# A change to a kernel

A Trainium2 kernel in Tile. Each change is traced through the code before it is run; then its result is given, and at the end why.

## The inputs

From the reference program:

~~~python
D_MODEL = 1024
BATCH = 1
SEQ = 1024
DEPTH = 1
GRID_W = 64
CTX_LEN = 256
D_BRANCH = D_MODEL // 2
NA_HEAD_DIM = 64
NA_HEADS = D_BRANCH // NA_HEAD_DIM
WIN_ROWS = 8
WIN_COLS = 16
Q_COLS = 16
BAND_COLS = min(Q_COLS + WIN_COLS, GRID_W)
SHORT_CONV_W = 3
CONF_CONV_W = 31
N_BRANCH = 3
EPS = 1e-6
NEG_INF = -1e30
A_Q = 0 * D_BRANCH
A_K = 1 * D_BRANCH
A_V = 2 * D_BRANCH
A_Z = 3 * D_BRANCH
B_B = 4 * D_BRANCH
B_C = 5 * D_BRANCH
B_V = 6 * D_BRANCH
B_Z = 7 * D_BRANCH
C_GLU = 8 * D_BRANCH
C_Z = 10 * D_BRANCH
GATES = 11 * D_BRANCH
D_IN = GATES + N_BRANCH * D_MODEL
kernel_name = 'hybrid_na_shortconv_conformer_dit'
_drawn_inputs = setup_inputs
def setup_inputs(seed: int = 0) -> dict:
    key = jax.random.key(seed)
    ks = jax.random.split(key, 20)
    def nrm(k, shape, scale):
        return jax.random.normal(k, shape, jnp.float32) * scale
    return {
        'x': nrm(ks[0], (BATCH, SEQ, D_MODEL), 1.0),
        'c': nrm(ks[1], (BATCH, D_MODEL), 1.0),
        'ctx': nrm(ks[2], (BATCH, CTX_LEN, D_MODEL), 1.0),
        'c_ctx': nrm(ks[3], (D_MODEL,), 1.0),
        'norm_g': 1.0 + nrm(ks[4], (DEPTH, D_MODEL), 0.05),
        'w_ada': nrm(ks[5], (DEPTH, D_MODEL, 3 * D_MODEL), D_MODEL ** -0.5),
        'b_ada': nrm(ks[6], (DEPTH, 3 * D_MODEL), 0.02),
        'w_in': nrm(ks[7], (DEPTH, D_MODEL, D_IN), D_MODEL ** -0.5),
        'q_norm_g': 1.0 + nrm(ks[8], (DEPTH, NA_HEAD_DIM), 0.05),
        'k_norm_g': 1.0 + nrm(ks[9], (DEPTH, NA_HEAD_DIM), 0.05),
        'rpb': nrm(ks[10], (DEPTH, NA_HEADS, 2 * WIN_ROWS - 1, 2 * WIN_COLS - 1), 0.1),
        'conv_short_w': nrm(ks[11], (DEPTH, SHORT_CONV_W, D_BRANCH), SHORT_CONV_W ** -0.5),
        'conv_conf_w': nrm(ks[12], (DEPTH, CONF_CONV_W, D_BRANCH), CONF_CONV_W ** -0.5),
        'conv_conf_b': nrm(ks[13], (DEPTH, D_BRANCH), 0.02),
        'ln_conf_g': 1.0 + nrm(ks[14], (DEPTH, D_BRANCH), 0.05),
        'ln_conf_b': nrm(ks[15], (DEPTH, D_BRANCH), 0.02),
        'w_out_a': nrm(ks[16], (DEPTH, D_BRANCH, D_MODEL), D_BRANCH ** -0.5),
        'w_out_b': nrm(ks[17], (DEPTH, D_BRANCH, D_MODEL), D_BRANCH ** -0.5),
        'w_out_c': nrm(ks[18], (DEPTH, D_BRANCH, D_MODEL), D_BRANCH ** -0.5),
        'w_o': nrm(ks[19], (DEPTH, D_MODEL, D_MODEL), D_MODEL ** -0.5),
    }
def setup_inputs(seed=0):
    import zlib
    import numpy as np
    out = dict(_drawn_inputs(seed))
    spreads = {}
    factors = {'ctx': 3.369,
     'q_norm_g': 8.0,
     'k_norm_g': 8.0,
     'rpb': 49.503,
     'conv_conf_b': 8.0,
     'ln_conf_g': 7.172,
     'ln_conf_b': 27.228}
    for name, (base, spread) in spreads.items():
        noise = np.random.default_rng([zlib.crc32(name.encode()), seed]).standard_normal(out[name].shape)
        drawn = base * np.exp(spread * noise) if base else spread * noise
        out[name] = __import__('jax').numpy.asarray(drawn.astype(out[name].dtype))
    for name, factor in factors.items():
        out[name] = (out[name] * factor).astype(out[name].dtype)
    return out
~~~

## The kernel

This version passes the check below. Parts that the changes do not touch are left out, as marked.

~~~python
from contextlib import ExitStack
import concourse.bass as bass
import concourse.tile as tile
from concourse import mybir
from concourse._compat import with_exitstack
from concourse.masks import make_identity
F32 = mybir.dt.float32
F32R = mybir.dt.float32r
BF16 = mybir.dt.bfloat16
AF = mybir.ActivationFunctionType
ALU = mybir.AluOpType
AX = mybir.AxisListType
PSUM = bass.MemoryType.PSUM
DRAM = bass.MemoryType.DRAM
P = 128
D = 1024
KT = 8
S = 1024
L = 256
EPS = 1e-6
HD = 64
IMG_W = 48
TYPE_OFF = (0, 288, 672)
MASK_N = 960
QB = 8
SPAN = 384
KINDS = ((TYPE_OFF[1], 3, 0, 0), (TYPE_OFF[0], 2, 0, SPAN), (TYPE_OFF[2] + 96, 2, 1, SPAN + 256))
# ... lines 28 to 43 stand in the diff
    nc = tc.nc
    pe, act, dve, pool = nc.tensor, nc.scalar, nc.vector, nc.gpsimd
    cst = ctx.enter_context(tc.tile_pool(name="cst", bufs=1))
    hp_pool = ctx.enter_context(tc.tile_pool(name="hT", bufs=1, reuse_waits="tile"))
    edge = ctx.enter_context(tc.tile_pool(name="edge", bufs=1, side="right"))
    edge.tile([P, 32], F32, name="edge")
    rp = ctx.enter_context(tc.tile_pool(name="rp", bufs=6, side="right"))
    wctx = ExitStack()
    wp = wctx.enter_context(tc.tile_pool(name="w", bufs=9, side="right"))
    dram = ctx.enter_context(tc.tile_pool(name="dram", bufs=1, space=DRAM))
    mctx = ExitStack()
    ps_m = mctx.enter_context(tc.tile_pool(name="ps_m", bufs=2, space=PSUM))
    ps_q = mctx.enter_context(tc.tile_pool(name="ps_q", bufs=1, space=PSUM))
    small = cst.tile([P, 56], F32, name="pad0")
    ident = cst.tile([P, P], F32, name="ident")
    make_identity(nc, ident)
    half_neg = cst.tile([P, 8], F32, name="half_neg")
    pool.memset(half_neg, -0.5)
    def const(src, shape, name):
        t = cst.tile(shape, F32, name=name)
        nc.sync.dma_start(t, src)
        return t
    def rsqrt_mean(dst, ss, n, k):
        pool.tensor_scalar(out=dst, in0=ss, scalar1=1.0 / n, scalar2=EPS, op0=ALU.mult, op1=ALU.add)
        state["pow"] = pool.tensor_tensor(out=dst, in0=dst, in1=half_neg[:, :k], op=ALU.pow)
    def split_chunk(src, n, lo_eng, raw=None):
        wp = state["wp"]
        if raw is None:
            raw = wp.tile([P, 384], F32, tag="wr", name="wr", bufs=3)
            nc.sync.dma_start(raw[:, :n], src)
        hi = wp.tile([P, 384], F32R, tag="wh", name="wh")
        act.copy(hi[:, :n], raw[:, :n])
        lo = wp.tile([P, 384], F32R, tag="wl", name="wl")
        lo_eng.tensor_tensor(out=lo[:, :n], in0=raw[:, :n], in1=hi[:, :n].bitcast(F32), op=ALU.subtract)
        return hi, lo
    def load_w(src, kts, lo_eng):
        parts = []
        for k0 in range(0, kts, 3):
            n = min(3, kts - k0)
            hi, lo = split_chunk(src[:, k0 * P : (k0 + n) * P], n * P, lo_eng)
# ... lines 84 to 86 left out
    def mm3(ps, terms):
        n = len(terms)
        for i, (ah, al, bh, bl) in enumerate(terms):
# ... lines 90 to 105 left out
    B512 = [slice(0, 512), slice(512, 1024)]
# ... lines 107 to 124 left out
    def lead(n):
        kind, i, _ = plan[n]
        return {"bz": BZ, "b_start": CG, "gate": GT, "b_end": BG, "cz": CZ, "za": ZA}[kind] + i
    state = {"wp": wp}
    qg8 = cst.tile([P, 1], F32, name="qg8")
    kgn = cst.tile([P, 1], F32, name="kgn")
    def qkv(hp, w=None, cts=None, first=(), mid=None):
# ... lines 132 to 136 left out
        def image(ts):
            for t in ts:
                sl = slice(t * P, (t + 1) * P)
                if t < len(first):
                    ps = first[t]
# ... lines 142 to 145 left out
                raw = a1.tile([P, 384], F32, tag="raw", name="raw", bufs=3)
                act.copy(raw, ps[:, :384])
                norm(raw[:, :256], tm, 4)
                nc.scalar.dma_start(vd[hp][sl, :], raw[:, 256:])
                tms.append(tm)
                if t % 4 == 3:
# ... lines 152 to 154 left out
                    for i in range(4):
                        pe.transpose(out=v[:, 2 * i : 2 * i + 2], in_=tms[i][:, :P], identity=ident)
                    act.activation(qT[:, :, hf * HD : hf * HD + HD], ps.rearrange("p (j n) -> p j n", j=8), AF.Identity, scale=qg8)
                    ps = ps_q.tile([P, 512], F32, tag="q", name="psk")
                    v = ps.rearrange("p (j r c) -> p r j c", j=8, r=8, c=8)
                    for i in range(4):
                        pe.transpose(out=v[:, 2 * i : 2 * i + 2], in_=tms[i][:, P:], identity=ident)
                    act.activation(kT[:, :, hf * HD : hf * HD + HD], ps.rearrange("p (j n) -> p j n", j=8), AF.Identity, scale=kgn)
                    tms.clear()
        def values():
            vb = a1.tile([P, 8, P], F32, tag="vb", name="vb")
            vsrc = vd[hp].rearrange("(r j c) d -> j r c d", r=16, j=8, c=8)
            for j in range(8):
                state["vb"] = nc.sync.dma_start(vb[:, j, :], vsrc[j])
            return vb
        def context():
            if not state["vc"]:
                a1.tile([P, 2 * L], F32R, tag="cht", name="cht", bufs=4)
            state["vc"] = 1
# ... lines 174 to 190 left out
            for t in range(2):
                tm = a1.tile([P, 256], F32, tag="tm", name="tmc", bufs=5)
                raw = a1.tile([P, 384], F32, tag="raw", name="rawc", bufs=3)
                act.copy(raw[:, :256], pc[t][:, :256])
                norm(raw[:, :P], tm[:, :P], 2)
                pe.transpose(out=pst_[:, t * P : (t + 1) * P], in_=tm[:, :P], identity=ident)
                raws.append(raw)
            state["kc"] = state["pow"], state["red"], state["sq"]
            act.activation(kcT, pst_[:, :L], AF.Identity, scale=kgn)
            for t, raw in enumerate(raws):
                for h in range(2):
                    hs = slice(h * HD, h * HD + HD)
                    hi, lo = vc[h][:, t, hs], vc[h][:, t, HD - h * HD : P - h * HD]
                    src = raw[:, P + h * HD : P + h * HD + HD]
                    act.copy(hi, src)
                    with tc.issue_after(state["kc"][0].ins):
                        pool.tensor_tensor(out=lo, in0=src, in1=hi.bitcast(F32), op=ALU.subtract)
# ... lines 208 to 217 left out
        state[hp] = (qT, kT, kcT, vb, vc)
    def norm(ps, dst, n):
        sq = a1.tile([P, 256], F32, tag="sqh", name="sqh", bufs=1)
        state["sq"] = act.activation(sq[:, : n * HD], ps, AF.Square)
        ss = cst.tile([P, 4], F32, tag="ssh", name="ssh", bufs=3)
        state["red"] = dve.tensor_reduce(out=ss[:, :n], in_=sq[:, : n * HD].rearrange("p (h d) -> p h d", d=HD), axis=AX.X, op=ALU.add)
        rsqrt_mean(ss[:, :n], ss[:, :n], HD, n)
        dve.tensor_tensor(out=dst.rearrange("p (h d) -> p h d", d=HD), in0=ps.rearrange("p (h d) -> p h d", d=HD),
                          in1=ss[:, :n].rearrange("p (h o) -> p h o", o=1).broadcast_to([P, n, HD]), op=ALU.mult)
# ... lines 227 to 229 left out
        return hlf[o][k][:, part, sl.start - o * 512 : sl.stop - o * 512]
    chd = dram.tile([KT, P, 2 * L], F32, name="chd")
    def tmp(name="tmp"):
        return rp.tile([P, 512], F32, tag="tmp", name=name)
    mkd = dram.tile([2, P, MASK_N], F32, name="mkd")
    rpd = dram.tile([8, HD, 16, IMG_W], F32, name="rpd")
    def eight_columns():
        nc.sync.dma_start(mkd.rearrange("w (h c) n -> h w (c n)", c=8), mask.rearrange("h (r w c) n -> (h r) w (c n)", w=2, c=8))
        nc.sync.dma_start(rpd.rearrange("a (r c) k m -> (a r) (c k m)", c=8),
# ... lines 239 to 247 stand in the diff
    def glu_steps(i, load, bank):
        sg = []
        w = load(wz[CGL + i])
        for b in range(2):
            ps = bank("gps")
            mm3(ps, [(w[k][0], w[k][1], hcols(0, k, B512[b]), hcols(1, k, B512[b])) for k in range(KT)])
            t = tmp("flt")
            act.activation(t, ps, AF.Tanh, scale=0.5)
            sg.append(t)
        yield
        w = load(wz[CA + i])
        for b in range(2):
            ps = bank("aps")
            mm3(ps, [(w[k][0], w[k][1], hcols(0, k, B512[b]), hcols(1, k, B512[b])) for k in range(KT)])
            dve.scalar_tensor_tensor(out=sg[b], in0=sg[b], scalar=1.0, in1=ps, op0=ALU.add, op1=ALU.mult)
            nc.sync.dma_start(ud[i][:, B512[b]], sg[b])
    with tc.tile_pool(name="st", bufs=1) as st, tc.tile_pool(name="ps_t", bufs=1, space=PSUM) as pst:
        zr = rp.tile([P, 512], F32R, tag="tmp", name="zr")
        dve.tensor_copy(zr, half_neg[:, 0:1].broadcast_to([P, 512]))
        warm = pst.tile([P, 512], F32, tag="t", name="warm", bufs=NT)
        for i in range(WARM):
            pe.matmul(warm, zr[:, :P], zr, start=True, stop=True)
        def row4k(name, dt=F32):
            return st.tile([P, D], dt, tag="row", name=name, bufs=ROWS)
        def four(t):
            return t.rearrange("p (a b n) -> p a b n", a=2, b=2)
# ... lines 274 to 334 stand in the diff
        dx = small[:, 36:52].rearrange("p (k j) -> p k j", j=2)
# ... lines 336 to 354 stand in the diff
                o, sl = first[t][:, :384], slice(t * P, t * P + P)
                pe.matmul(o, hcols(0, k, sl), w0[k][0], start=k == 0, stop=False)
                pe.matmul(o, hcols(0, k, sl), w0[k][1], start=False, stop=False)
                pe.matmul(o, hcols(1, k, sl), w0[k][0], start=False, stop=k == KT - 1)
        gated = []
        def load_rows(src, quarters=None):
            if quarters:
                hi, lo = ([t[:, i] for t in quarters[2 * n : 2 * n + 2] for i in range(2)] for n in range(2))
            else:
                hi, lo = ([t[:, o : o + 256] for o in range(0, D, 256)] for t in (row4k("ghi", F32R), row4k("glo", F32R)))
# ... lines 365 to 371 stand in the diff
        def second(k):
            hlf[1].append(hp_pool.tile([P, 2, 512], F32R, tag=f"hb{k}", name=f"hb{k}"))
            modulated(k, x1, 0, hcols(0, k, slice(512, 768)), hcols(1, k, slice(512, 768)))
            outer(k, (4, 5))
        for k in range(KT):
            raw = tmp("wraw")[:, :384]
            nc.sync.dma_start(raw, wqkv[0, :, k * 384 : k * 384 + 384])
            if k:
                wa.append(load_w_ada(k))
                image_ada(k)
            w0.append([wp.tile([P, 384], F32R, tag=t, name=t) for t in ("wh", "wl")])
            act.copy(w0[k][0], raw)
            with tc.issue_after(state["ada"].ins):
# ... lines 385 to 405 stand in the diff
        dve.tensor_scalar(out=kgn, in0=kg_t, scalar1=-1.0, scalar2=None, op0=ALU.mult)
# ... lines 407 to 420 stand in the diff
                c = two(row4k("ch0", F32R))
                for i in range(2):
                    modulated(k + i, xc, 1, c[:, i, :L], c[:, i, L:], dve, pool)
                state["chd"] = nc.sync.dma_start(chd[k : k + 2].rearrange("k p n -> p k n"), c.bitcast(F32))
                ch0.append(c)
        def middle():
            g = glu_steps(0, lambda src: gated.pop() if gated else load_rows(src), lambda name: pst.tile([P, 512], F32, tag="k", name=name, bufs=3))
            for c in (0, 1, 0):
                context_h() if c else next(g, None)
            with tc.issue_after(state["rows"].ins):
                eight_columns()
        w1raw = []
        for k in range(0, RAW1, 2):
            r = row4k("w1raw")
            nc.sync.dma_start(r[:, :768], wqkv[1, :, k * 384 : k * 384 + 768])
            w1raw += [r[:, :384], r[:, 384:768]]
        qkv(0, w0, ch0, first, middle)
        w1 = [split_chunk(wqkv[1, :, k * 384 : k * 384 + 384], 384, (dve, pool)[k % 2], w1raw[k] if k < RAW1 else None)
              for k in range(KT)]
    with tc.tile_pool(name="at", bufs=1, reuse_waits="tile") as at, \
            tc.tile_pool(name="ps_s", bufs=1, space=PSUM) as ps_s, \
            tc.tile_pool(name="ps_p", bufs=2, space=PSUM) as ps_p:
        mk = at.tile([P, 768], BF16, name="mk")
        o = 0
        for src, j, w, _ in KINDS:
            mt_ = tmp("mt_")
            nc.sync.dma_start(mt_[:, : j * 96], mkd[w, :, src : src + j * 96])
            act.copy(mk[:, o : o + j * 96], mt_[:, : j * 96])
            o += j * 96
        biases = []
        for h in range(2):
            t = at.tile([P, SPAN + 512], F32, name=f"bias{h}")
            with tc.issue_after(state["kc"][0].ins):
# ... lines 454 to 456 left out
        for h in range(2):
            t = at.tile([P, QB, P], F32R, name=f"qlz{h}")
            with tc.issue_after(state["kc"][0].ins):
# ... lines 460 to 462 left out
        def stacks(hp, h):
            qT, kT, kcT, vb, vc = state[hp]
# ... lines 465 to 471 left out
            act.copy(qd[hs], qT[hs])
            act.copy(qd[os], qT[hs])
            dve.tensor_tensor(out=ql[hs], in0=qT[hs], in1=qd[hs].bitcast(F32), op=ALU.subtract)
            act.copy(kc[hs], kcT[hs])
            dve.tensor_tensor(out=kc[os], in0=kcT[hs], in1=kc[hs].bitcast(F32), op=ALU.subtract)
            act.copy(ks[hs], kT[hs])
            dve.tensor_tensor(out=ks[os], in0=kT[hs], in1=ks[hs].bitcast(F32), op=ALU.subtract)
            act.copy(vs[:, :, hs], vb[:, :, hs])
            pool.tensor_tensor(out=vs[:, :, os], in0=vb[:, :, hs], in1=vs[:, :, hs].bitcast(F32), op=ALU.subtract)
            return qd, ql, ks, kc, vs, vc[h]
        def bias_of(head):
            t = biases[head % 2]
            for r0 in (0, 6):
# ... lines 485 to 487 left out
                for hf in range(2):
                    hs = slice(hf * HD, hf * HD + HD)
                    o = 0
                    for (_, j, _, to), m in zip(KINDS, FIRST_COL):
# ... lines 492 to 499 left out
        def scores(b0, qd, ql, ks, kc, bias):
            sc = ps_s.tile([P, 2, L], F32, tag="sc", name="sc")
            mn = cst.tile([P, 8], F32, tag="mn", name="mn", bufs=4)
            pts = []
            for i in range(2):
                pe.matmul(sc[:, i], qd[:, b0 + i], kc, start=True, stop=False)
                pe.matmul(sc[:, i], ql[:, b0 + i], kc, start=False, stop=True)
            dve.tensor_reduce(out=mn[:, 0:2], in_=sc, axis=AX.X, op=ALU.min)
            for i in range(2):
# ... lines 509 to 515 left out
                pt = at.tile([P, SPAN + L], F32, tag="pt", name="pt", bufs=4)
                pl, pc = pt[:, SPAN - n : SPAN], pt[:, SPAN:]
                dve.tensor_tensor_reduce(pl, sl[:, :n], bias[:, o : o + n], 1.0, mn[:, i : i + 1], ALU.add, ALU.min, mn[:, 2 + i : 3 + i])
                e = act.activation(pc, sc[:, i], AF.Exp, bias=mn[:, 2 + i : 3 + i], scale=-1.0, accum_out=mn[:, 4 + 2 * i : 5 + 2 * i])
                act.activation(pl, pl, AF.Exp, bias=mn[:, 2 + i : 3 + i], scale=-1.0, accum_out=mn[:, 5 + 2 * i : 6 + 2 * i])
                pts.append((pt, n))
            state.setdefault("exp", e)
            dve.tensor_reduce(out=mn[:, 0:2], in_=mn[:, 4:8].rearrange("p (i a) -> p i a", a=2), axis=AX.X, op=ALU.add)
            dve.reciprocal(out=mn[:, 0:2], in_=mn[:, 0:2])
            for i, (pt, n) in enumerate(pts):
                dve.tensor_scalar(out=pt[:, SPAN - n :], in0=pt[:, SPAN - n :], scalar1=mn[:, i : i + 1], scalar2=None, op0=ALU.mult)
            return pts
        def turned(srcs, hi, lo, dims):
            pp = ps_p.tile([P, 512], F32, tag="pp", name="pp")
            for c, src in enumerate(srcs):
                pe.transpose(out=pp[:, c * P : c * P + P], in_=src, identity=ident)
            v = pp[:, : len(srcs) * P].rearrange("p (c n) -> p c n", c=dims)
            act.copy(hi, v)
            dve.tensor_tensor(out=lo, in0=v, in1=hi.bitcast(F32), op=ALU.subtract)
        def attend(hp):
            ya = at.tile([P, 16, 64], F32, tag="ya", name="ya", bufs=1)
            for h in range(2):
                bias = bias_of(2 * hp + h)
                with tc.issue_after(state["exp"].ins) if hp == 0 and h else ExitStack():
# ... lines 540 to 542 left out
                for half in range(2):
                    q0, k0 = 4 * half, 3 * half
                    py = ps_s.tile([P, 512], F32, tag="py", name="py")
                    sent = []
                    def weigh(w, s0, s1, o, last=False):
                        for part in phl:
                            state["py"] = pe.matmul(py[:, o * P : (o + s1 - s0) * P], w, part[:, s0:s1].rearrange("p s n -> p (s n)"),
                                                    start=not sent, stop=last and part is phl[1], skip_group_check=True)
# ... lines 551 to 556 left out
                    for b0 in (q0, q0 + 2):
                        pts = scores(b0, qd, ql, ks, kc, bias)
                        for i, (pt, n) in enumerate(pts):
# ... lines 560 to 563 left out
                            turned([pt[:, SPAN - n + c * P : SPAN - n + c * P + P] for c in range(j1 - j0)], *view, j1 - j0)
                        r0 = 12 + b0 - q0
                        view = [t[:, 12:].rearrange("p (t q) n -> p t q n", t=2)[:, :, b0 - q0 : b0 - q0 + 2].rearrange("p t q n -> p t (q n)") for t in phl]
                        turned([pt[:, SPAN + t * P : SPAN + t * P + P] for t in range(2) for pt, _ in pts], *view, 2)
# ... lines 568 to 583 left out
        def quarter_part(part, n, w, ps):
# ... lines 585 to 590 left out
            kind, i, _ = plan[n]
# ... lines 592 to 661 left out
        eng.tensor_tensor(out=lo, in0=src, in1=hi.bitcast(F32), op=ALU.subtract)
    def sub(eng, dst, a, b):
        eng.tensor_tensor(out=dst, in0=a, in1=b, op=ALU.subtract)
# ... lines 665 to 687 left out
    for src in (early[0], early_s[1]):
# ... lines 689 to 704 left out
    def conv_steps():
        for i in range(4):
# ... lines 707 to 711 left out
            for j in range(31):
                src = u[:, j : j + S]
# ... lines 714 to 724 left out
        for _ in range(n):
            next(conv, None)
    def wsplit(src, eng):
        hi = wq.tile([P, 512], F32R, tag="wh", name="wh", bufs=8)
# ... lines 729 to 750 left out
    def group(ct0, ct1, use0, use1, raw=None, sums=None, wa=None, wf=None, n=None):
        p1 = s512("p1", "hs", 4)
        if not raw:
            raw = []
# ... lines 755 to 815 left out
        hi, lo = of("yb", name), of("yb", name)
# ... lines 817 to 821 left out
        hi, lo = (of(("ya1", "ya0")[i // 2], "ya") for _ in range(2))
# ... lines 823 to 849 left out
    def last_two(cts, uses):
        raw, sums = [], []
# ... lines 852 to 922 left out
    def silu_out(dst):
        def use(b, t):
            o = tmp("silu")
            act.activation(o, t, AF.Silu)
            nc.sync.dma_start(dst[:, B512[b]], o)
        return use
    def b_start(n, i):
# ... lines 930 to 933 left out
        def meet(b, t):
            if b == 0 and b not in held and n not in c11d:
                c = tmp("c11")
                act.copy(c, t)
                t = c
            if b in held:
                pool.tensor_tensor(out=u[:, 1 + b * 512 : 513 + b * 512], in0=held[b], in1=t, op=ALU.mult)
# ... lines 941 to 945 left out
    def b_end(n, i, g, u):
        y = sp.tile([P, S], F32, tag="y", name="by", bufs=2)
        act.activation(y, u[:, 0:S], AF.Identity, scale=cs_t[:, i, 0:1])
        for j in (1, 2):
            dve.scalar_tensor_tensor(out=y, in0=u[:, j : j + S], scalar=cs_t[:, i, j : j + 1], in1=y, op0=ALU.mult, op1=ALU.add)
        def last(b, t):
            z = ev("zb")
            nc.sync.dma_start(z, zbd[i][:, B512[b]])
            (pool if b or n in c11d else dve).tensor_tensor(out=z, in0=t, in1=z, op=ALU.mult)
            pool.tensor_tensor(out=z, in0=z, in1=y[:, B512[b]], op=ALU.mult)
            nc.sync.dma_start(ysd[i][:, B512[b]], z)
        run(BG + i, GT + g, last, gate_out(g), n=ahead_n(n))
    for n, (kind, i, j) in enumerate(plan):
# ... lines 959 to 965 left out
        else:
            ct, dst = {"bz": (BZ, zbd), "za": (ZA, zad), "cz": (CZ, zcd)}[kind]
            if n == 0:
                kw.update(raw=early, sums=early_s, wa=ahead[0], wf=ahead[1])
            run(ct + i, ct + j, silu_out(dst[i]), silu_out(dst[j]), **kw)
    next(open_.pop(), None)
# ... lines 972 to 987 left out
    act.copy(onesr, ones)
    def loaded(src, name, t=None):
        t = big(name) if t is None else t
        nc.sync.dma_start(t, src)
        return t
    mt = [None] * KT
    M11, M21, M22, MT1, MT2, MT3, MT4, t4 = ([None] * 4 for _ in range(8))
    def halves(t):
        return t[:, :512], t[:, 512:]
    def part(blocks, j, kind, src):
        blocks[j] = halves(of(kind, "mb"))
        split(*blocks[j], src, dve)
    def merge(br, ys, beside=lambda dm, b: None):
        for dm in range(KT):
# ... lines 1002 to 1005 left out
            for b in range(2):
                sl = B512[b]
                ps = ps_x.tile([P, 512], F32, tag="x", name="ops") if dm or br != 1 else ps_l.tile([P, 512], F32, tag="l", name="ops")
                mm3(ps, [(w[k][0], w[k][1], ys[k][0][:, sl], ys[k][1][:, sl]) for k in range(4)])
                if br == 1:
                    dve.scalar_tensor_tensor(out=mt[dm][:, sl], in0=gs[:, sl], scalar=1.0, in1=ps, op0=ALU.add, op1=ALU.mult)
                else:
                    dve.scalar_tensor_tensor(out=ps, in0=gs[:, sl], scalar=1.0, in1=ps, op0=ALU.add, op1=ALU.mult)
# ... lines 1014 to 1018 left out
    def blocks(dm, b, ps):
        j = dm % 4
        t1, m12 = halves(mt[j])
        if b == 0:
            first_half[dm] = ps
            part((M11, M21)[dm // 4], j, ("ya0", "cv")[dm // 4], ps)
            if dm < 4:
                act.copy(t1, ps)
            return
        ps0 = first_half[dm]
        if dm < 4:
            act.copy(m12, ps)
            sub(dve, ps0, ps, t1)
            part(MT1, j, "ya1", ps0)
            act.copy(t1, ps0)
        else:
# ... lines 1035 to 1038 left out
            act.copy(t1, ps)
# ... lines 1040 to 1043 left out
    gate = cst.tile([P, KT], F32, name="gate")
    def ltmp(name):
        return bp.tile([P, 512], F32, tag="ltmp", name=name, bufs=2)
    def col_sums(src_fn, res):
        for b in range(2):
# ... lines 1049 to 1053 left out
            for i in range(4):
# ... lines 1055 to 1059 left out
                if i:
                    total(*ready.pop(0))
                yield
            total(*ready.pop(0))
            res.append(ps)
    def square(i, b):
        t = ltmp("sq")
        act.activation(t, cv[i][:, B512[b]], AF.Square)
        return t
    def norm_steps():
        sums = []
        yield from col_sums(lambda i, b: cv[i][:, B512[b]], sums)
        for b in range(2):
            for i in range(4):
                dve.scalar_tensor_tensor(out=cv[i][:, B512[b]], in0=sums[b], scalar=-1.0 / 512, in1=cv[i][:, B512[b]], op0=ALU.mult, op1=ALU.add)
# ... lines 1075 to 1081 stand in the diff
                dve.tensor_tensor_reduce(j[:, :P], sums[b][:, t * P : (t + 1) * P], ident, 1.0, 0.0, ALU.mult, ALU.add,
                                         var[:, b * 4 + t : b * 4 + t + 1])
            yield
        yield
        yield
        rsqrt_mean(var, var, 512, KT)
        for _ in range(3):
            yield
        rstd = []
        diags = []
        for b in range(2):
            j = ltmp("diag")
            for t in range(4):
                dve.tensor_scalar(out=j[:, t * P : t * P + P], in0=ident, scalar1=var[:, b * 4 + t : b * 4 + t + 1], scalar2=None, op0=ALU.mult)
            diags.append(j)
        for _ in range(4):
# ... lines 1098 to 1103 left out
        for i in range(4):
            z = loaded(zcd[i], "zcin")
            yh, yl_ = (of("yb", n) for n in ("ych", "ycl"))
            for b in range(2):
                c = cv[i][:, B512[b]]
                dve.tensor_tensor(out=c, in0=rstd[b], in1=c, op=ALU.mult)
                act.activation(c, c, AF.Silu, bias=lnb_t[:, i : i + 1], scale=lng_t[:, i : i + 1])
                yield
                pool.tensor_tensor(out=z[:, B512[b]], in0=z[:, B512[b]], in1=c, op=ALU.mult)
                split(yh[:, B512[b]], yl_[:, B512[b]], z[:, B512[b]], dve)
                yield
            yc_s.append((yh, yl_))
    def gate_steps():
        cr = big("cr")
        nc.sync.dma_start(cr, crow[0:1, :].broadcast_to([P, D]))
        crs = big("crs")
        act.activation(crs, cr, AF.Silu)
        for k in range(KT):
            gw = big("gw")
            nc.sync.dma_start(gw, w_ada[2, k])
            yield
            dve.tensor_tensor_reduce(gw, gw, crs, 1.0, 0.0, ALU.mult, ALU.add, gate[:, k : k + 1])
        dve.tensor_tensor(out=gate, in0=gate, in1=b_t[:, 16:24], op=ALU.add)
        dve.tensor_scalar(out=gate, in0=gate, scalar1=0.5, scalar2=None, op0=ALU.mult)
# ... lines 1128 to 1135 left out
    def beside_b(dm, b):
# ... lines 1137 to 1140 left out
        for _ in range(3 if dm > 1 else 0):
# ... lines 1142 to 1144 left out
    def beside_a(dm, b):
        for _ in range(2):
# ... lines 1147 to 1149 left out
    for _ in steps:
        pass
    for _ in gsteps:
        pass
    merge(2, yc_s)
    def m_splits(j):
        with tc.issue_after(state["fin"].ins):
            t2, t3 = halves(mt[j])
            for blk, src in ((MT2, t2), (MT3, t3), (MT4, t4[j])):
                blk[j] = halves(hp_pool.tile([P, S], F32R, tag=f"ha{j}", name="mb") if blk is MT4 else of("yb", "mb"))
                ps = ps_l.tile([P, 512], F32, tag="l", name="copy")
                act.copy(ps, src)
# ... lines 1162 to 1164 left out
    def w_sum(name, a, b, op):
        state["ws"] = state.get("ws", 0) + 1
        t = bp.tile([P, 512], F32, tag=("lnh", "lnl")[state["ws"] % 2], name=name, bufs=3)
# ... lines 1168 to 1176 left out
    def put(dm, b, ps, base):
        o = tmp("o")
        dve.scalar_tensor_tensor(out=o, in0=ps, scalar=gate[:, dm : dm + 1], in1=base, op0=ALU.mult, op1=ALU.add)
        nc.sync.dma_start(out[dm, :, B512[b]], o)
    held = [None] * 4
    def fin_first(n):
# ... lines 1183 to 1186 left out
        state["fin"] = act.copy(p1, a)
# ... lines 1188 to 1194 left out
        nc.sync.dma_start(xr, xT[2 * n][:, B512[0]])
        product(a, w12, M21, False, True)
        put(2 * n, 0, a, xr)
    def fin_rest(n):
        p1, v = held[n]
        a11, a12, a21, a22 = w_rows(n)
        x0, x1 = big("xr"), big("xr")
        nc.sync.dma_start(x0[:, B512[1]], xT[2 * n][:, B512[1]])
# ... lines 1203 to 1216 left out
        for i, (x_, b, t) in enumerate(((x0, 1, g), (x1, 1, g), (x1, 0, f))):
            dm = 2 * n + (i > 0)
            dve.scalar_tensor_tensor(out=x_[:, B512[b]], in0=t, scalar=gate[:, dm : dm + 1], in1=x_[:, B512[b]], op0=ALU.mult, op1=ALU.add)
        if e is not None:
            put(2 * n, 1, e, x0[:, B512[1]])
# ... lines 1222 to 1224 left out
        put(2 * n + 1, 1, d, x1[:, B512[1]])
        if e is None:
            put(2 * n, 1, corner(), x0[:, B512[1]])
        product(d, wsplit(a22, dve), MT4, False, True)
        put(2 * n + 1, 0, d, x1[:, B512[0]])
# ... lines 1230 to 1232 left out
    for j, ns in enumerate(((0, 1), (2,), (2, 3), (3,))):
# ... lines 1234 to 1238 left out
def _mask():
    import numpy as np
    m = np.zeros((2, P, MASK_N), np.float32)
    for hf in range(2):
        for ty, cb in enumerate((0, 1, 3)):
# ... lines 1244 to 1246 left out
            rs = np.clip(r - 4, 0, 8)
# ... lines 1248 to 1256 left out
def arrays(i):
# ... lines 1258 to 1260 left out
    w_in, w_ada = a["w_in"][0], a["w_ada"][0]
    x = a["x"][0]
    rp = np.pad(a["rpb"][0], ((0, 0), (4, 5), (8, 9)))
    sh, sr, sc = rp.strides
# ... lines 1265 to 1297 left out
def kernel(**inputs):
    from concourse.bass_utils import run_bass_kernel_spmd
    import numpy as np
    ins = arrays(inputs)
# ... lines 1302 to 1304 left out
~~~

## The check

Each version is built for the chip and then run in the instruction-level simulator with its race detector on. The run must end, and the outputs must be finite and agree with the reference within bounds. A version can fail by a data race, a semaphore race, a deadlock, NaN or inf, wrong values, a read of memory that it has not written, or a refusal by the build. The simulator fills memory that was never written with NaN and refuses most reads of bytes that still belong to an earlier tile. Tile gives a tile its slot at its first write; tiles of one tag take their slots in the order in which the code first writes them, while other ready work may be reordered; a deadlock over slots is found when the kernel is built.

## Change 1, to the kernel above

~~~diff
--- before.py
+++ after.py
@@ -28,16 +28,16 @@
 FIRST_COL = (0, 8, 0)
 BIAS_AT = (SPAN, 0, SPAN + 256)
 SLOTS = 20
-WARM = 10
+WARM = 4
+BETWEEN = 2
 NT = 2
 ROWS = 15
 LAG = 3
 EARLY = 6
 BEHIND = 4
 RAW1 = 6
-GATED = 6
+GATED = 7
 CTX_AT = (8, 3, 3, 3)
-CTX_ROWS = {5: 4, 4: 5, 3: 6, 2: 7, 1: 7, 0: 7}
 @with_exitstack
 def tile_hybrid(ctx: ExitStack, tc, x, xT, cx, cond, crow, ng, w_ada, b_ada, wqkv, wz,
                 wout, wo, qg, kg, rpbs, mask, cs, cf, cfb, lng, lnb, out):
@@ -239,9 +239,8 @@
                           rpbs.rearrange("a (r w c) k m -> w (a r) (c k m)", w=2, c=8)[0])
     a1ctx = ExitStack()
     a1 = a1ctx.enter_context(tc.tile_pool(name="a1", bufs=1))
-    A_t = cst.tile([P, KT, 2], F32, name="A_t")
+    AB = cst.tile([P, 2, KT, 2], F32, name="AB")
     state["vc"] = 0
-    B_t = cst.tile([P, KT, 2], F32, name="B_t")
     def glu(i):
         for _ in glu_steps(i, lambda src: load_w(src, KT, pool), lambda name: ps_m.tile([P, 512], F32, tag="m", name=name)):
             pass
@@ -274,61 +273,70 @@
         def two(t):
             return t.rearrange("p (a n) -> p a n", a=2)
         cond_t = const(cond, [P, KT, 2], "cond_t")
-        cst.tile([P, KT, 2], F32, name="sig")
+        ab = cst.tile([P, 2, KT, 2], F32, name="ab")
         act.activation(cond_t, cond_t, AF.Silu)
-        def silu_rows(i):
+        def silu_rows(i, banks=None):
             r = st.tile([P, D], F32, name=("sc", "sc1")[i])
             for h in range(2):
-                ps = pst.tile([P, 512], F32, tag="t", name="c_ps", bufs=NT)
+                ps = banks[h] if banks else pst.tile([P, 512], F32, tag="t", name="c_ps", bufs=NT)
                 for k in range(4):
-                    pe.transpose(out=ps[:, k * P : k * P + P], in_=cond_t[:, 4 * h + k, i : i + 1].broadcast_to([P, P]), identity=ident)
-                if i:
-                    act.copy(r[:, B512[h]], ps)
-                else:
-                    dve.tensor_copy(r[:, B512[h]], ps)
+                    state["c_ps"] = pe.transpose(out=ps[:, k * P : k * P + P], in_=cond_t[:, 4 * h + k, i : i + 1].broadcast_to([P, P]), identity=ident)
+                with tc.issue_after(state["sq0"].ins) if i else ExitStack():
+                    if i or h:
+                        act.copy(r[:, B512[h]], ps)
+                    else:
+                        dve.tensor_copy(r[:, B512[h]], ps)
             return four(r)
-        def load_w_ada(k):
+        def load_w_ada(k, js=(0, 1)):
             ws = []
-            for j in (1, 0):
+            for j in js:
                 w = four(hp_pool.tile([P, D], F32, tag=f"hb{7 - 2 * k - j}", name="wada") if 2 * k + j < EARLY else row4k("wada"))
-                nc.sync.dma_start(w, four(w_ada[j, k]))
+                nc.sync.dma_start(w, four(w_ada[1 - j, k]))
                 ws.append(w)
             return ws
         def load_x(src, t, x_):
             nc.sync.dma_start(x_, four(src[t * P : (t + 1) * P, :]))
             return x_
-        def normed(xt, eng=dve):
+        def normed(xt, eng=dve, behind=None):
             sq = st.tile([P, 2, 2, 256], BF16, tag="sq", name="sq")
             n = state["x"] = state.get("x", -1) + 1
             ss, rs = small[:, n : n + 1], small[:, 10 + n : 11 + n]
-            act.activation(sq, xt, AF.Square, accum_out=ss)
+            state["xsq"] = act.activation(sq, xt, AF.Square, accum_out=ss)
             rsqrt_mean(rs, ss, D, 1)
-            if eng is act:
-                act.activation(xt, xt, AF.Identity, scale=rs)
-            else:
-                eng.tensor_scalar(out=xt, in0=xt, scalar1=rs, scalar2=None, op0=ALU.mult)
+            with tc.issue_after(state[behind].ins) if behind else ExitStack():
+                if eng is act:
+                    state["xs"] = act.activation(xt, xt, AF.Identity, scale=rs)
+                else:
+                    eng.tensor_scalar(out=xt, in0=xt, scalar1=rs, scalar2=None, op0=ALU.mult)
             return xt
         def modulated(k, tiles, i, hi, lo, on=act, sub=dve):
             n = len(tiles) * P
             pt = pst.tile([P, 512], F32, tag="t", name="xT_ps", bufs=NT)
             for j, xt in enumerate(tiles):
-                pe.transpose(out=pt[:, j * P : (j + 1) * P], in_=xt[:, k // 4, k % 4 // 2, k % 2 * P : k % 2 * P + P], identity=ident)
-            a, b = A_t[:, k, i : i + 1], B_t[:, k, i : i + 1]
+                ins = pe.transpose(out=pt[:, j * P : (j + 1) * P], in_=xt[:, k // 4, k % 4 // 2, k % 2 * P : k % 2 * P + P], identity=ident)
+                if k == 0 and tiles is x0:
+                    with tc.issue_after(ins.ins):
+                        busy(BETWEEN)
+            a, b = AB[:, i, k, 0:1], AB[:, i, k, 1:2]
             act.activation(hi, pt[:, :n], AF.Identity, bias=b, scale=a)
             xh = st.tile([P, 512], F32, tag="xh", name="xh", bufs=3)
             if on is act:
-                act.activation(xh[:, :n], pt[:, :n], AF.Identity, bias=b, scale=a)
+                ins = act.activation(xh[:, :n], pt[:, :n], AF.Identity, bias=b, scale=a)
+                if n == 512:
+                    state["xh"] = ins
             else:
                 dve.tensor_scalar(out=xh[:, :n], in0=pt[:, :n], scalar1=a, scalar2=b, op0=ALU.mult, op1=ALU.add)
             sub.tensor_tensor(out=lo, in0=xh[:, :n], in1=hi.bitcast(F32), op=ALU.subtract)
         sc = silu_rows(0)
         ng_t = const(ng, [P, KT], "ng_t")
         b_t = const(b_ada, [P, 24], "b_t")
-        b1 = cst.tile([P, KT], F32, name="b1")
-        pool.tensor_scalar(out=b1, in0=b_t[:, 8:16], scalar1=1.0, scalar2=None, op0=ALU.add)
+        pool.tensor_copy(ab[:, 0, :, 1:2], b_t[:, :8].rearrange("p (k o) -> p k o", o=1))
+        pool.tensor_scalar(out=ab[:, 0, :, 0:1], in0=b_t[:, 8:16].rearrange("p (k o) -> p k o", o=1), scalar1=1.0, scalar2=None, op0=ALU.add)
+        pool.tensor_copy(ab[:, 1, :, 0:1], ng_t.rearrange("p (k o) -> p k o", o=1))
+        pool.memset(ab[:, 1, :, 1:2], 1.0)
+        wa = [load_w_ada(0, (0,))]
         x0 = [load_x(x, t, four(a1.tile([P, D], F32, tag=("qT", "kT", "vb")[t], name="xt")) if t < 3 else four(row4k("xt"))) for t in range(4)]
-        wa = [load_w_ada(0)]
-        scx = silu_rows(1)
+        wa[0] += load_w_ada(0, (1,))
         first = [ps_m.tile([P, 512], F32, tag="m", name="ps") for t in range(2)]
         first += [pst.tile([P, 512], F32, tag="k", name="ps", bufs=3) for t in range(3)]
         first.append(ps_q.tile([P, 512], F32, tag="q", name="ps"))
@@ -336,19 +344,31 @@
         w0 = []
         def image_ada(k):
             junk = st.tile([P, 2, 2, 256], BF16, tag="junk", name="junk", bufs=1)
-            da = small[:, 20 + 2 * k : 22 + 2 * k]
             for j in range(2):
-                dve.scalar_tensor_tensor(out=junk, in0=wa[k][j], scalar=1.0, in1=sc, op0=ALU.mult, op1=ALU.mult,
-                                         accum_out=da[:, j : j + 1])
-            dve.tensor_scalar(out=A_t[:, k, 0:1], in0=da[:, 0:1], scalar1=b1[:, k : k + 1], scalar2=ng_t[:, k : k + 1], op0=ALU.add, op1=ALU.mult)
-            state["ada"] = dve.tensor_scalar(out=B_t[:, k, 0:1], in0=da[:, 1:2], scalar1=b_t[:, k : k + 1], scalar2=None, op0=ALU.add)
+                d, t = small[:, 20 + 2 * k + j : 21 + 2 * k + j], AB[:, 0, k, j : j + 1]
+                state["ada"] = dve.scalar_tensor_tensor(out=junk, in0=wa[k][j], scalar=1.0, in1=sc, op0=ALU.mult, op1=ALU.mult, accum_out=d)
+                state[f"ada{j}"] = dve.tensor_scalar(out=t, in0=d, scalar1=ab[:, 0, k, j : j + 1], scalar2=None if j else ab[:, 1, k, 0:1],
+                                  op0=ALU.add, **({} if j else {"op1": ALU.mult}))
         def ctx_ada(i):
             k, j = i // 2, i % 2
+            if i < EARLY:
+                w = four(row4k("wada"))
+                nc.sync.dma_start(w, four(w_ada[1 - j, k]))
+            else:
+                w = wa[k][j]
             junk = st.tile([P, 2, 2, 256], BF16, tag="junk", name="junk", bufs=1)
-            dve.scalar_tensor_tensor(out=junk, in0=wa[k][j], scalar=1.0, in1=scx, op0=ALU.mult, op1=ALU.mult, accum_out=dx[:, k, j : j + 1])
+            dve.scalar_tensor_tensor(out=junk, in0=w, scalar=1.0, in1=scx, op0=ALU.mult, op1=ALU.mult, accum_out=dx[:, k, j : j + 1])
+        def busy(n):
+            for _ in range(n):
+                pe.matmul(first[0], zr[:, :P], zr, start=True, stop=True)
+        with tc.issue_after(state["c_ps"].ins):
+            busy(2 * WARM)
         image_ada(0)
-        for xt in x0:
-            normed(xt)
+        for n, xt in enumerate(x0):
+            normed(xt, behind=f"ada{n // 3}")
+        state["sq0"] = state["xsq"]
+        with tc.issue_after(state["c_ps"].ins):
+            scx = silu_rows(1, first[4:])
         x1 = []
         def outer(k, ts):
             for t in ts:
@@ -365,7 +385,8 @@
             for o in range(4):
                 raw = wp.tile([P, 384], F32, tag="wr", name="wr", bufs=3)
                 state["rows"] = nc.sync.dma_start(raw[:, :256], src[:, o * 256 : o * 256 + 256])
-                act.copy(hi[o], raw[:, :256])
+                with tc.issue_after(state["xs"].ins):
+                    act.copy(hi[o], raw[:, :256])
                 dve.tensor_tensor(out=lo[o], in0=raw[:, :256], in1=hi[o].bitcast(F32), op=ALU.subtract)
             return [(hi[k // 2][:, k % 2 * P : k % 2 * P + P], lo[k // 2][:, k % 2 * P : k % 2 * P + P]) for k in range(KT)]
         hlf.append([])
@@ -385,21 +406,17 @@
                 dve.tensor_tensor(out=w0[k][1], in0=raw, in1=w0[k][0].bitcast(F32), op=ALU.subtract)
             modulated(k, x0, 0, hcols(0, k, B512[0]), hcols(1, k, B512[0]))
             outer(k, range(4))
-            with tc.issue_after(state["ada"].ins):
-                for i in CTX_ROWS:
-                    if CTX_ROWS[i] == k:
-                        ctx_ada(i)
-            if k == 1:
+            if k == 2:
                 x1 += [normed(load_x(x, t, four(row4k("xt"))), act) for t in (4, 5)]
             if k >= LAG:
                 second(k - LAG)
+            if k == KT - 1:
+                x2 = [normed(load_x(x, t, four(row4k("xt"))), act, "xh") for t in (6, 7)]
             if k == GATED:
                 gated.append(load_rows(wz[CGL], [a1.tile([P, 2, 256], F32R, tag="cht", name="grow", bufs=4) for _ in range(4)]))
-            if k == KT - 1:
-                x2 = [normed(load_x(x, t, four(row4k("xt"))), act) for t in (6, 7)]
         for k in range(KT - LAG, KT):
             second(k)
-        late = [i ^ 1 for i in range(2 * KT) if i ^ 1 not in CTX_ROWS]
+        late = [*range(EARLY, 2 * KT), *range(EARLY)]
         qg_t = const(qg, [P, 1], "qg_t")
         kg_t = const(kg, [P, 1], "kg_t")
         dve.tensor_scalar(out=qg8, in0=qg_t, scalar1=HD ** -0.5, scalar2=None, op0=ALU.mult)
@@ -407,14 +424,13 @@
         def rest_image():
             for k in range(KT):
                 modulated(k, x2, 0, hcols(0, k, slice(768, S)), hcols(1, k, slice(768, S)), (act, dve)[k % 2])
-                with tc.issue_after(state["ada"].ins):
-                    for i in late[: 1 + k % 2]:
-                        ctx_ada(late.pop(0))
         rest_image()
+        with tc.issue_after(state["ada"].ins):
+            for i in late:
+                ctx_ada(i)
         xc = [normed(load_x(cx, t, four(row4k("xt"))), (dve, act)[t]) for t in range(2)]
-        pool.tensor_tensor(out=A_t[:, :, 1], in0=dx[:, :, 0], in1=b1, op=ALU.add)
-        pool.tensor_tensor(out=A_t[:, :, 1], in0=A_t[:, :, 1], in1=ng_t, op=ALU.mult)
-        pool.tensor_tensor(out=B_t[:, :, 1], in0=dx[:, :, 1], in1=b_t[:, :8], op=ALU.add)
+        pool.tensor_tensor(out=dx, in0=dx, in1=ab[:, 0], op=ALU.add)
+        pool.tensor_tensor(out=AB[:, 1], in0=dx, in1=ab[:, 1], op=ALU.mult)
         ch0 = []
         def context_h():
             for k in range(0, KT, 2):
@@ -1075,7 +1091,7 @@
                 yield
         sums = []
         yield from col_sums(square, sums)
-        var = cst.tile([P, KT], F32, name="var")
+        var = small[:, :KT]
         for b in range(2):
             for t in range(4):
                 j = ltmp("junk")
~~~

### Trace

1. The hunks in order:
   - Constants: WARM 10→4, BETWEEN=2, GATED 6→7, CTX_ROWS dropped.
   - cst: `A_t` and `B_t` become `AB` [P,2,8,2]; `sig` becomes `ab` [P,2,8,2]; `b1` is dropped.
   - `silu_rows` takes `banks`, records `c_ps` and, for scx (i=1), puts its act copies behind `sq0`.
   - `load_w_ada` takes `js`; `normed` takes `behind` and records `xsq` and `xs`.
   - `modulated` calls `busy(BETWEEN)` at k=0, reads `AB` and records `xh`.
   - Pool fills `ab`; the loads of x0 and wa[0] are interleaved.
   - `image_ada` is rewritten; `ctx_ada` reloads six weight rows into tag "row".
   - `busy` writes `first[0]`; `silu_rows(1, first[4:])` moves behind the x0 norms.
   - `load_rows` copies sit behind `xs`; x1 moves to k=2; x2 comes before the gated load; all `ctx_ada` calls run after `rest_image`.
   - The context A/B formula is rewritten; `var` becomes `small[:, :KT]`.

2. cst bytes. Removed: 64+64 (A_t, B_t), 64 (sig), 32 (b1), 32 (var) = 256. Added: 128+128 = 256. All sizes are multiples of 32 bytes, so the sum is unchanged.

3. Does the order of w_ada halves survive? The old code looped `for j in (1, 0)` loading `w_ada[j, k]`, so `ws[0]` held half 1 in tag hb{6-2k}, or a row. The new code has j=0 load `w_ada[1 - j, k]`, again half 1, now in hb{7-2k}. `wa[0]` is built by `(0,)` and then `+= (1,)`, giving two entries in the same order. For k=0..2 the tags are hb7 to hb2, each used once.

4. The image formula. `ab[:,0,:,0]` = b_t[8:16]+1, `ab[:,1,:,0]` = ng, `ab[:,0,:,1]` = b_t[:8], `ab[:,1,:,1]` = 1. For j=0: (d + b+1)*ng into `AB[:,0,k,0]`. For j=1: d + b into `AB[:,0,k,1]`, with no op1. `modulated` reads `AB[:, i, k, 0:1]` as scale and `1:2` as bias. These equal the old A_t and B_t. Columns of d are 20+2k+j, so 20..35; dx has 36..51; `small` has 56.

5. The context formula. dx + ab[:,0] gives (scale+b+1, shift+b); times ab[:,1] gives (·ng, ·1). Shapes are [P,8,2] on all operands, F32 in SBUF, legal for Pool. Is every dx column written? `late` = 6..15 then 0..5, all sixteen. For i<6 the reload is `w_ada[1 - j, k]` with k=i//2, the same half as wa[k][j]. The in-place add touches each partition from its own core only, so the Q7 cross-core hazard does not arise, and the following multiply reads the same partitions.

6. Do hb slots free up in time? `second(2)` at k=5 writes hb2, last read as wa[2][1] by `image_ada(2)`. `second(7)` writes hb7, read by `image_ada(0)`. `ctx_ada` no longer reads any hb tile, since `if i < EARLY` reloads. So no later reader sits behind these writes.

7. Do fifteen rows suffice when ten wa rows are held until the end? First writes in order: x0[3] (1), x1 at k=2 (3), wa[3] (5), wa[4] (7), wa[5] (9), wa[6] (11), wa[7] (13), x2 at k=7 (15). Exactly 15, with no release needed. The gated load at k=7 uses four "cht" tiles, not rows.

8. The sixteenth row is reload 0. x0[3] is released by `modulated(7, x0)`, x1 by `second(7)`, x2 by `rest_image`, and wa[3..7] by ctx_ada(6..15), all earlier in the code and none needing a reload. Six reloads are each freed by their own DVE pass. Then xc 2, w1raw 3, ch0 4 and ghi/glo 2 make 11 live at most. The slot chain has no cycle.

9. `issue_after` edges. x0 scalings follow ada0, ada0, ada0, ada1 (n//3), set by `image_ada(0)` above on DVE. Those need wa[0], sc and ab, none derived from x0. The act copies of scx follow `sq0`, the fourth x0 square, which needs only the x0 load; scx is first read in late `ctx_ada`. x2's act scaling follows `xh`, set at n==512 with `on is act`, true for x0 calls. It is the k=7 one, already traced.

10. The gated copies follow `xs`, x2's second scaling. That needs the x2 DMA (slots 14 and 15, free) and Pool's rsqrt. Gated raws rotate over three "wr" slots, whose copies wait on `xs`, while the x2 loads are traced before those DMAs. The second `load_rows` finds xc[1]'s `xs`, also traced earlier and needing no ghi row. No edge points backwards.

11. PSUM. `silu_rows(1, first[4:])` writes all 512 columns of first[4] (tag "k") and first[5] (ps_q). Act copies read both, and later `outer(k,(4,5))` starts in `second(0)`. Tile tracks that write-after-read per bank. First[4] is now written before first[2] and first[3]: does that starve a slot? bufs=3 and first[2] to first[4] are the tag's first three tiles, so each still has one. The group's first matmul has `start=k == 0`; as the Trainium skill's PSUM page states, that clears the bits of the whole bank and overwrites, so transpose leftovers vanish from the 384 columns that `outer` writes.

12. `busy` writes first[0] with start=True, 8 times, and then 2 per transpose at k=0, four tiles giving 8. `outer(0, ...)` comes after them in code, writes the same bank on the same engine and begins with start. No accumulation group is open in first[0] during busy, since `modulated(0, x0, ...)` precedes `outer(0, range(4))`. The operand `zr` is a tag "tmp" tile of six; it stays live to k=0, with only wraw taken meanwhile. It holds finite -0.5. `busy` is defined before its first call, and `tiles is x0` is false for x1, x2 and xc.

13. x1 at k=2 precedes `second(0)` at k=3; x2 at k=7 precedes `rest_image`. x counters stay 0..9, so ss uses columns 0..9 and rs 10..19.

14. `var = small[:, :KT]`: columns 0..7 hold sums of squares consumed long before. `tensor_tensor_reduce` writes all eight columns (b*4+t) before `rsqrt_mean(var, var, 512, KT)`. `small` lives in cst, open to the end, so Tile orders these accesses. Whether omitted lines rebind `small` or read `b1` or `A_t` is not visible.

15. Weighing: the riskiest new access is the row ring, filled to exactly 15 before the reloads. It is closed by `late = [*range(EARLY, 2 * KT), *range(EARLY)]`, which releases the held rows before any reload is wanted. The next is the reuse of first[4] and first[5], closed by the tracked read and `start=k == 0`. No fault was found in the printed lines, so the forecast is that the version passes, with slot deadlock as the residual risk.

Verdict before the run: it passes the check (chance of passing: 86 in 100).

### Result

The version passed the check. It also gave the right result on a Trainium2 chip.

## Why change 1 passed

A near version read memory that it had not written, or went out of bounds:

~~~text
RuntimeError: Attempt to read data for sbuf tensor pad0_79 (id: 6) accessed memory that's partially uninitialized
~~~

From that version to this one (the hunks that bear on the fault; 8 others are left out):

~~~diff
--- before.py
+++ after.py
@@ -38,5 +39,4 @@
 GATED = 7
 CTX_AT = (8, 3, 3, 3)
-CTX_ROWS = {}
 @with_exitstack
 def tile_hybrid(ctx: ExitStack, tc, x, xT, cx, cond, crow, ng, w_ada, b_ada, wqkv, wz,
@@ -342,17 +345,29 @@
         def image_ada(k):
             junk = st.tile([P, 2, 2, 256], BF16, tag="junk", name="junk", bufs=1)
-            da = small[:, 20 + 2 * k : 22 + 2 * k]
             for j in range(2):
-                state["ada"] = dve.scalar_tensor_tensor(out=junk, in0=wa[k][j], scalar=1.0, in1=sc, op0=ALU.mult, op1=ALU.mult,
-                                                        accum_out=da[:, j : j + 1])
-            pool.tensor_tensor(out=da, in0=da, in1=ab[:, 0, k], op=ALU.add)
-            pool.tensor_tensor(out=AB[:, k], in0=da, in1=ab[:, 1, k], op=ALU.mult)
+                d, t = small[:, 20 + 2 * k + j : 21 + 2 * k + j], AB[:, 0, k, j : j + 1]
+                state["ada"] = dve.scalar_tensor_tensor(out=junk, in0=wa[k][j], scalar=1.0, in1=sc, op0=ALU.mult, op1=ALU.mult, accum_out=d)
+                state[f"ada{j}"] = dve.tensor_scalar(out=t, in0=d, scalar1=ab[:, 0, k, j : j + 1], scalar2=None if j else ab[:, 1, k, 0:1],
+                                  op0=ALU.add, **({} if j else {"op1": ALU.mult}))
         def ctx_ada(i):
             k, j = i // 2, i % 2
+            if i < EARLY:
+                w = four(row4k("wada"))
+                nc.sync.dma_start(w, four(w_ada[1 - j, k]))
+            else:
+                w = wa[k][j]
             junk = st.tile([P, 2, 2, 256], BF16, tag="junk", name="junk", bufs=1)
-            dve.scalar_tensor_tensor(out=junk, in0=wa[k][j], scalar=1.0, in1=scx, op0=ALU.mult, op1=ALU.mult, accum_out=dx[:, k, j : j + 1])
+            dve.scalar_tensor_tensor(out=junk, in0=w, scalar=1.0, in1=scx, op0=ALU.mult, op1=ALU.mult, accum_out=dx[:, k, j : j + 1])
+        def busy(n):
+            for _ in range(n):
+                pe.matmul(first[0], zr[:, :P], zr, start=True, stop=True)
+        with tc.issue_after(state["c_ps"].ins):
+            busy(2 * WARM)
         image_ada(0)
-        for xt in x0:
-            normed(xt)
+        for n, xt in enumerate(x0):
+            normed(xt, behind=f"ada{n // 3}")
+        state["sq0"] = state["xsq"]
+        with tc.issue_after(state["c_ps"].ins):
+            scx = silu_rows(1, first[4:])
         x1 = []
         def outer(k, ts):
@@ -391,19 +407,15 @@
             modulated(k, x0, 0, hcols(0, k, B512[0]), hcols(1, k, B512[0]))
             outer(k, range(4))
-            with tc.issue_after(state["ada"].ins):
-                for i in CTX_ROWS:
-                    if CTX_ROWS[i] == k:
-                        ctx_ada(i)
-            if k == 1:
+            if k == 2:
                 x1 += [normed(load_x(x, t, four(row4k("xt"))), act) for t in (4, 5)]
             if k >= LAG:
                 second(k - LAG)
             if k == KT - 1:
-                x2 = [normed(load_x(x, t, four(row4k("xt"))), act) for t in (6, 7)]
+                x2 = [normed(load_x(x, t, four(row4k("xt"))), act, "xh") for t in (6, 7)]
             if k == GATED:
                 gated.append(load_rows(wz[CGL], [a1.tile([P, 2, 256], F32R, tag="cht", name="grow", bufs=4) for _ in range(4)]))
         for k in range(KT - LAG, KT):
             second(k)
-        late = [i ^ 1 for i in range(2 * KT) if i ^ 1 not in CTX_ROWS]
+        late = [*range(EARLY, 2 * KT), *range(EARLY)]
         qg_t = const(qg, [P, 1], "qg_t")
         kg_t = const(kg, [P, 1], "kg_t")
@@ -413,12 +425,11 @@
             for k in range(KT):
                 modulated(k, x2, 0, hcols(0, k, slice(768, S)), hcols(1, k, slice(768, S)), (act, dve)[k % 2])
-                with tc.issue_after(state["ada"].ins):
-                    for i in late[: 1 + k % 2]:
-                        ctx_ada(late.pop(0))
         rest_image()
+        with tc.issue_after(state["ada"].ins):
+            for i in late:
+                ctx_ada(i)
         xc = [normed(load_x(cx, t, four(row4k("xt"))), (dve, act)[t]) for t in range(2)]
-        pool.tensor_tensor(out=A_t[:, :, 1], in0=dx[:, :, 0], in1=b1, op=ALU.add)
-        pool.tensor_tensor(out=A_t[:, :, 1], in0=A_t[:, :, 1], in1=ng_t, op=ALU.mult)
-        pool.tensor_tensor(out=B_t[:, :, 1], in0=dx[:, :, 1], in1=b_t[:, :8], op=ALU.add)
+        pool.tensor_tensor(out=dx, in0=dx, in1=ab[:, 0], op=ALU.add)
+        pool.tensor_tensor(out=AB[:, 1], in0=dx, in1=ab[:, 1], op=ALU.mult)
         ch0 = []
         def context_h():
~~~

The easiest place to break was the context modulation, which reads all sixteen `dx` columns, 36 to 51 of `small`. `small` is the tile named "pad0", and nothing fills it beforehand. Here `late = [*range(EARLY, 2 * KT), *range(EARLY)]` lists 6..15 and then 0..5, and `for i in late:` calls `ctx_ada(i)` on each. Every column is therefore written before `pool.tensor_tensor(out=dx, in0=dx, in1=ab[:, 0], op=ALU.add)` reads it.

The near version had `CTX_ROWS = {}`, so `late` held sixteen entries. It drained them only through `for i in late[: 1 + k % 2]:` inside `rest_image`. Over eight trips that is 1+2+1+2+1+2+1+2 = 12 calls. Entries 12 to 15 stayed in the list, so `dx[:, 6]` and `dx[:, 7]`, columns 48 to 51, were never written. Likely the reader was `in0=dx[:, :, 0]`; the message names only `pad0_79`, "partially uninitialized".

The kernel before the change used the same loop safely: six `CTX_ROWS` entries ran earlier and left ten, within the twelve calls. The rule comes from the checker's treatment of unwritten memory; the count comes from the code.

The six `i < EARLY` calls reload their weights into "row" tiles, so they do not depend on the `hb` tiles that `second` takes over.

The trace in hindsight. The forecast was right. Step 5 decided it: it asked whether every `dx` column is written and counted "6..15 then 0..5, all sixteen", which is what the near version failed. Step 15 ranked the row ring as riskiest instead; the near run shows that coverage of `dx` was a real break point. The pass settles the doubts over the ring of fifteen rows (steps 7 and 8), the `issue_after` edges (9 and 10), the shared banks (11 and 12), and whether an omitted line rebinds or reads a removed name in a harmful way (14, which rested on left-out lines).

To carry over. When work is moved between a table of early calls and a leftover list drained by a fixed number of pops per trip, count the pops against the list's length, and check that every column read afterwards has had its writer run.
